# A change to a kernel

A Trainium2 kernel in raw Bass. Each change is traced through the code before it is run; then its result is given, and at the end why.

## The inputs

From the reference program:

~~~python
D_MODEL = 1024
BATCH = 1
SEQ = 1024
DEPTH = 2
DEC_BATCH = 1
DEC_SEQ = 32
PAST_LEN = 1024
CHUNK = 64
Q_BLOCK = 128
N_EVEN = (DEPTH + 1) // 2
N_ODD = DEPTH // 2
MLA_HEADS = 8
MLA_Q_LORA = 256
MLA_KV_LORA = 128
MLA_NOPE = 64
MLA_ROPE = 32
MLA_V = 64
ROPE_THETA = 10000.0
MLA_SCALE = (MLA_NOPE + MLA_ROPE) ** -0.5
SWA_HEADS = 8
SWA_KV_HEADS = 2
SWA_HD = 64
WINDOW = 128
WINDOW_CHUNKS = WINDOW // CHUNK
SWA_SCALE = SWA_HD ** -0.5
DSA_HEADS = 8
DSA_KV_HEADS = 2
DSA_HD = 128
IDX_HEADS = 8
IDX_DIM = 64
TOPK_MAX = 256
DSA_SCALE = DSA_HD ** -0.5
IDX_W_SCALE = (IDX_HEADS * IDX_DIM) ** -0.5
EVEN_IN = MLA_Q_LORA + MLA_KV_LORA + MLA_ROPE + (SWA_HEADS + 2 * SWA_KV_HEADS) * SWA_HD
EVEN_OUT = MLA_HEADS * MLA_V + SWA_HEADS * SWA_HD
ODD_IN = (DSA_HEADS + 2 * DSA_KV_HEADS) * DSA_HD + IDX_HEADS * IDX_DIM + IDX_DIM + IDX_HEADS
ODD_OUT = DSA_HEADS * DSA_HD
D_FF = 2816
CONV_W = 3
REL_BUCKETS = 32
REL_MAX_DIST = 1024
REL_HEADS = 8
LN_EPS = 1e-5
~~~

The reference program's inputs, by name, type and shape:

~~~text
x_prompt: float32 [1, 1024, 1024]
x_sample: float32 [1, 32, 1024]
cache_mla_latent: float32 [1, 1, 1024, 128]
cache_mla_kpe: float32 [1, 1, 1024, 32]
cache_swa_k: float32 [1, 1, 128, 2, 64]
cache_swa_v: float32 [1, 1, 128, 2, 64]
cache_dsa_k: float32 [1, 1, 1024, 2, 128]
cache_dsa_v: float32 [1, 1, 1024, 2, 128]
cache_dsa_idx_k: float32 [1, 1, 1024, 64]
state_ffn_conv: float32 [2, 1, 2, 5632]
c_prompt: float32 [1, 1024]
c_sample: float32 [1, 1024]
rel_bias: float32 [32, 8]
w_ada: float32 [2, 1024, 6144]
b_ada: float32 [2, 6144]
ln_mix_g: float32 [2, 1024]
ln_mix_b: float32 [2, 1024]
ln_ffn_g: float32 [2, 1024]
ln_ffn_b: float32 [2, 1024]
w_in_even: float32 [1, 1024, 1184]
g_q_lora: float32 [1, 256]
g_kv_lora: float32 [1, 128]
w_uq: float32 [1, 256, 768]
w_ukv: float32 [1, 128, 1024]
swa_sinks: float32 [1, 8]
w_out_even: float32 [1, 1024, 1024]
w_in_odd: float32 [1, 1024, 2120]
w_out_odd: float32 [1, 1024, 1024]
ffn_w_in: float32 [2, 1024, 5632]
ffn_conv_w: float32 [2, 3, 5632]
ffn_conv_b: float32 [2, 5632]
ffn_w_out: float32 [2, 2816, 1024]
~~~

## The kernel

This version passes the check below. Parts that the changes do not touch are left out, as marked.

~~~python
from contextlib import ExitStack, contextmanager
import numpy as np
import concourse.bass as bass
from concourse import mybir
F32 = mybir.dt.float32
F32R = mybir.dt.float32r
ALU = mybir.AluOpType
ACT = mybir.ActivationFunctionType
AX = mybir.AxisListType
P = 128
D = 1024
KT = D // P
TP, TS = 1024, 32
N = TP + TS
NTOK = 3
# ... lines 16 to 35 left out
EVEN_W = 1216
# ... lines 37 to 39 left out
class Chain:
    def __init__(self, eng, sem):
        self.eng, self.sem, self.n, self.extra = eng, sem, 0, 0
# ... lines 43 to 45 left out
    def issue(self, ins):
        ins.then_inc(self.sem, 1)
        self.n += 1
    def wait(self, standing=None):
        self.eng.wait_ge(self.sem, self.extra + self.n)
# ... lines 51 to 53 left out
    def loop(self, rounds, per, first=0):
        with self.eng.Fori(first, rounds) as i:
# ... lines 56 to 61 left out
class Machine:
    def __init__(self, nc, ctx, dram):
        self.nc, self.ctx, self.d, self.held = nc, ctx, dram, []
        sb = self.sb
        self.xT = sb("xT", [P, KT, N])
# ... lines 67 to 81 left out
    def sem(self, name):
        self.held.append(self.nc.alloc_semaphore(name=name))
        return self.held[-1]
# ... lines 85 to 100 left out
def down_stage(m, tag, wd, rhs, layer, part, ctx):
# ... lines 102 to 107 left out
    loaded = [m.sem(f"wd{tag}_loaded{u}") for u in range(2)]
    names = ("w_hi", "w_lo", "x_hi", "x_lo", "ready", "added", "scaled", "turns")
    S = {n: m.sem(f"down{tag}_{n}") for n in names}
# ... lines 111 to 113 left out
    with nc.Block() as block:
        @block.sync
        def _(sp):
            for u in range(2):
                sp.dma_start(raw[:, u], wd[u]).then_inc(loaded[u], 16)
            with sp.Fori(1, ROUNDS) as i:
                for u in range(2):
                    sp.wait_ge(S["w_lo"], i * 2 + (u - 1))
                    sp.dma_start(raw[:, u], wd[bass.ds(i * 2 + u, 1)]
                                 .rearrange("a p k m -> (a p) k m")).then_inc(loaded[u], 16)
        @block.gpsimd
        def _(pool):
            def high(i, u):
                pool.wait_ge(loaded[u], i * 16 + 16)
                if not isinstance(i, int):
                    pool.wait_ge(S["ready"], i * BANKS + (u - 1) * NTOK)
                    pool.sem_inc(S["turns"], 1)
# ... lines 131 to 133 left out
            with pool.Fori(1, ROUNDS) as i:
# ... lines 135 to 137 left out
        def _(act):
            for k in range(KT):
                nc.scalar.activation(xh[:, k], rhs[:, k], ACT.Copy).then_inc(S["x_hi"], 1)
            for k in range(KT):
                nc.scalar.activation(m.xT[:, k], m.xT[:, k], ACT.Copy, scale=ALPHA).then_inc(S["scaled"], 1)
        @block.tensor
        def _(pe):
# ... lines 145 to 160 left out
            with pe.Fori(1, ROUNDS) as i:
                tiles(i, False)
        @block.vector
        def _(dve):
# ... lines 165 to 167 left out
            def tiles(i, last):
                for u in range(2):
                    for t in range(NTOK):
                        bank = u * NTOK + t
                        dve.wait_ge(S["ready"], i * BANKS + (bank + 1))
                        for s, c0, cn in segments(t):
                            x = m.xT[:, bass.ds(i * 2 + u, 1), t * NT + c0:t * NT + c0 + cn] \
                                .rearrange("p a n -> p (a n)")
                            g = m.mods[:, bass.ds(i * 2 + (gate + u), 1), s:s + 1].rearrange("p a n -> p (a n)")
                            ins = nc.vector.scalar_tensor_tensor(x, ps[:, bank, c0:c0 + cn], g, x, ALU.mult, ALU.add)
# ... lines 178 to 186 left out
            with dve.Fori(0, ROUNDS - 1) as i:
                tiles(i, False)
            tiles(ROUNDS - 1, True)
def norm_stage(m, layer, part, split=None, final=False, ahead=()):
# ... lines 191 to 194 left out
    S = {n: m.sem(f"ln{tag}_{n}") for n in names}
    base = 48 * (layer + part) + 24 * (1 - part)
    SHARE = 4
    with ExitStack() as c:
        rs = m.sb("rs" + tag, [P, N], c)
        cols = [slice(t * NT, (t + 1) * NT) for t in range(NTOK)]
        with nc.Block() as block:
            @block.tensor
            def _(pe):
                for t in range(NTOK):
                    for k in range(KT):
                        mm = nc.tensor.matmul(ps[:, t, 0:NT], m.ones[:], m.xT[:, k, cols[t]],
# ... lines 207 to 215 left out
            def _(act):
                for t in range(NTOK):
                    act.wait_ge(S["centred"], t + 1)
                    nc.scalar.activation(m.hT[:, :, cols[t]], m.xT[:, :, cols[t]], ACT.Square).then_inc(S["squared"], 1)
# ... lines 220 to 223 left out
                for t in range(NTOK):
                    for k in range(KT):
                        act.wait_ge(S["scaled"], t * KT + k + 1)
                        nc.scalar.activation(m.xT[:, k, cols[t]], m.xT[:, k, cols[t]], ACT.Identity,
# ... lines 228 to 233 left out
                    for k in range(SHARE):
                        for s, c0, cn in segments(t):
                            at = slice(t * NT + c0, t * NT + c0 + cn)
                            ins = nc.scalar.activation(m.hT[:, k, at], m.xT[:, k, at], ACT.Identity,
# ... lines 238 to 248 left out
            if split:
                @block.gpsimd
                def _(pool):
                    for tile, _, loaded, high, split_done in ahead:
                        if high is not None:
                            pool.wait_ge(loaded, 16)
                            nc.gpsimd.tensor_copy(high, tile).then_inc(split_done, 1)
                    low(pool, 0)
            if ahead:
                @block.sync
                def _(sp):
                    for tile, source, loaded, _, _ in ahead:
                        sp.dma_start(tile, source).then_inc(loaded, 16)
            @block.vector
            def _(dve):
                chain = Chain(dve, S["chain"])
                for t in range(NTOK):
                    dve.wait_ge(S["mean"], t + 1)
                    x = m.xT[:, :, cols[t]]
# ... lines 268 to 274 left out
                for t in range(NTOK):
                    dve.wait_ge(S["root"], t + 1)
                    for k in range(KT):
                        x = m.xT[:, k, cols[t]]
# ... lines 279 to 284 left out
                    for k in range(SHARE, KT):
                        dve.wait_ge(S["shifted"], t * KT + k + 1)
                        for s, c0, cn in segments(t):
                            at = slice(t * NT + c0, t * NT + c0 + cn)
                            ins = nc.vector.tensor_scalar(m.hT[:, k, at], m.xT[:, k, at],
# ... lines 290 to 296 left out
            if final:
                @block.sync
                def _(sp):
                    for t in range(NTOK):
                        sp.wait_ge(S["shifted"], (t + 1) * KT)
                        sp.dma_start(m.d["yT"][:, :, cols[t]], m.xT[:, :, cols[t]]).then_inc(S["stored"], 16)
                    sp.wait_ge(S["stored"], 16 * NTOK)
def wait(eng, sem, value):
    if not isinstance(value, int) or value > 0:
        eng.wait_ge(sem, value)
# ... lines 307 to 310 left out
class FfnPlan:
    PARTS = (6, 6, 5, 5)
    def __init__(self):
        self.items = []
        j = 0
        starts = [sum(self.PARTS[:f]) for f in range(4)]
# ... lines 317 to 335 left out
def ffn_stage(m, layer, hh, hl, ring, ctx):
# ... lines 337 to 346 left out
    raw, wh, wlo, loaded, w_hi = ring
# ... lines 348 to 350 left out
    names = ("w_lo", "u_ready", "u_moved", "down_ready", "added", "staged", "tap0", "tap2", "silu",
             "convolved", "gated", "kept", "zeroed", "scaled", "turns", "chain")
    S = {n: m.sem(f"ffn{layer}_{n}") for n in names}
    S["w_hi"] = w_hi
    def rounds(eng, kind, n, body, uniform):
# ... lines 356 to 361 left out
        elif count > first:
            with eng.Fori(first, count) as r:
                body(r)
    with nc.Block() as block:
        @block.sync
        def _(sp):
            for kind, j, n, f, tiles, downs in plan.walk():
                def body(r):
                    for b in range(2):
# ... lines 371 to 373 left out
                        wait(sp, S["w_lo"], i - 1)
# ... lines 375 to 384 left out
                        sp.dma_start(to, src).then_inc(loaded[b], 16)
                rounds(sp, kind, n, body, tiles > 0)
        @block.gpsimd
        def _(pool):
# ... lines 389 to 396 left out
            for item in plan.walk():
                kind, j, n, f, tiles, downs = item
                def body(r):
                    for b in range(2):
# ... lines 401 to 404 left out
                        pool.wait_ge(loaded[b], r * 16 + (8 * tiles + 16))
# ... lines 406 to 409 left out
                        pool.sem_inc(S["turns"], 1)
                        nc.gpsimd.tensor_copy(wh[:, b, 0:k], raw[:, b, 0:k]).then_inc(S["w_hi"], 1)
                    if kind == "up":
# ... lines 413 to 419 left out
                        pool.sem_inc(S["turns"], 1)
# ... lines 421 to 478 left out
        def _(act):
            for k in range(KT):
                nc.scalar.activation(m.xT[:, k], m.xT[:, k], ACT.Copy, scale=ALPHA).then_inc(S["scaled"], 1)
            act.wait_ge(S["zeroed"], 1)
            for kind, j, n, f, tiles, downs in plan.walk():
                if kind == "down":
                    continue
                def body(r):
                    at = j + r
                    act.wait_ge(S["staged"], at + 1)
                    for q in range(UNITS):
                        half, t = divmod(q, NTOK)
                        act.wait_ge(S["u_ready"], at * UNITS + (q + 1))
                        for s, c0, cn in segments(t):
                            to = t * NT + c0 + PAD * (s + 1)
                            ins = nc.scalar.activation(u_[:, half, to:to + cn], ps[:, q, c0:c0 + cn], ACT.Copy)
# ... lines 495 to 505 left out
        def _(dve):
# ... lines 507 to 515 left out
            for at_item, (kind, j, n, f, tiles, downs) in enumerate(items):
# ... lines 517 to 524 left out
                def up(r):
# ... lines 526 to 540 left out
                    for s, c0 in enumerate((TP, UW - PAD)):
                        to = m.convo[:, layer, at, 4 * s:4 * s + 4] if isinstance(r, int) else \
                            m.convo[:, layer, bass.ds(at, 1), 4 * s:4 * s + 4].rearrange("p a n -> p (a n)")
                        ins = nc.vector.tensor_copy(to.rearrange("p (h c) -> p h c", h=2), u_[:, :, c0:c0 + PAD])
# ... lines 545 to 560 left out
                def down(r):
                    for b in range(2):
                        following(r, b)
                        for t in range(NTOK):
                            bank = b * NTOK + t
                            dve.wait_ge(S["down_ready"], downs * (KT * NTOK) + r * UNITS + (bank + 1))
                            for s, c0, cn in segments(t):
                                cols = slice(t * NT + c0, t * NT + c0 + cn)
                                tile = r * 2 + b
                                if isinstance(r, int):
                                    x, g = m.xT[:, tile, cols], m.mods[:, gate + tile, s:s + 1]
                                else:
                                    x = m.xT[:, bass.ds(tile, 1), cols].rearrange("p a n -> p (a n)")
                                    g = m.mods[:, bass.ds(tile + gate, 1), s:s + 1].rearrange("p a n -> p (a n)")
                                ins = nc.vector.scalar_tensor_tensor(x, ps[:, bank, c0:c0 + cn], g, x, ALU.mult, ALU.add)
# ... lines 576 to 593 left out
class Keys:
    def __init__(self, q0, nq, key_tiles, sample=False, wide=False):
        self.q0, self.nq, self.tiles = q0, nq, key_tiles
        self.nk = sum(t[1] for t in key_tiles)
# ... lines 598 to 612 left out
SEL_AHEAD = (TOPK // 8 - sum(SEL_ROUNDS)) // 2
class Selection:
    def __init__(self, n, kb, buffers, units0):
# ... lines 616 to 618 left out
        self.chunks = [(a, min(kb.nk, a + width)) for a in range(0, kb.nk, width)]
        self.C = len(self.chunks)
def attention_stage(m, tag, blocks, kind, q_of, k_of, v_of, dv, rows, out_tile, bias_w=0, bias_of=None,
# ... lines 622 to 625 left out
    names = ("q_staged", "s_ready", "max_ready", "p_ready", "t_ready", "t_moved", "o_ready", "o_moved",
             "inv_ready", "chain", "turns") + ("pchain", "pool_turns") * bool(bias_w) + \
        ("mask_ready", "relu_free", "qi_staged") * bool(index)
    S = {n: m.sem(f"{tag}_{n}") for n in names}
# ... lines 630 to 632 left out
    with c:
# ... lines 634 to 673 left out
        def slots(eng, p, slot, chain=None, per=0, peel=False):
# ... lines 675 to 680 left out
            if first < 3:
                with chain.loop(3, per, first) if chain else eng.Fori(first, 3) as t:
# ... lines 683 to 696 left out
        def move(eng, p, t, u):
# ... lines 698 to 700 left out
            for g in range(p["G"]):
                eng.wait_ge(S["t_ready"], t_group(p, t, u) + (g + 1))
                if vector_moves:
                    eng.sem_inc(S["turns"], 1)
                bank = t_bank(p, t, u, g)
                part = kb.offsets[g * kb.per:(g + 1) * kb.per]
                at, full = g * kb.per * nq, sum(size == P for _, size, _ in part)
# ... lines 708 to 720 left out
        with nc.Block() as block:
            @block.gpsimd
            def _(pool):
# ... lines 724 to 736 left out
                for p in plan:
# ... lines 738 to 766 left out
                    if first < 4:
                        with chain.loop(4, per, int(first)) if chain else pool.Fori(int(first), 4) as t:
                            body(t)
            @block.tensor
            def _(pe):
# ... lines 772 to 812 left out
                def index_scores(p, h):
# ... lines 814 to 816 left out
                    for j, (a, b) in enumerate(s.chunks):
# ... lines 818 to 839 left out
            def _(act):
# ... lines 841 to 862 left out
                def index_relu(p, k):
                    for h in index_heads(p, k - 1):
# ... lines 865 to 867 left out
                        for j, (a, b) in enumerate(s.chunks):
# ... lines 869 to 893 left out
            def _(dve):
                chain = Chain(dve, S["chain"])
                def maxima(p, t, u):
# ... lines 897 to 902 left out
                    if bias_w:
# ... lines 904 to 906 left out
                        dve.sem_inc(S["turns"], 1)
# ... lines 908 to 923 left out
                    nq, n = p["kb"].nq, count(p, t, u)
                    dve.wait_ge(S["p_ready"], n + 1)
                    wait(dve, S["o_moved"], n - 1)
                    if sink:
                        chain.link(nc.vector.tensor_tensor(stat[0:nq, u, 2:3], stat[0:nq, u, 2:3],
                                                           stat[0:nq, u, 4:5], ALU.add))
                    nc.vector.reciprocal(stat[0:nq, u, 3:4], stat[0:nq, u, 2:3]).then_inc(S["inv_ready"], 1)
                def select(s, k):
                    sc = s.score[0:s.kb.nq, 0:s.kb.nk]
                    for n in range(2 * k):
                        chain.issue(nc.vector.match_replace(sc, best[0:s.kb.nq], sc, TAKEN) if n % 2 else
                                    nc.vector.max(best[0:s.kb.nq], sc))
                        yield n
                        chain.wait(S["turns"])
                def mask(s):
                    sc = s.score[0:s.kb.nq, 0:s.kb.nk]
                    ins = nc.vector.tensor_scalar(sc, sc, TAKEN / 2, NEG, ALU.is_gt, ALU.mult)
                    if not s.kb.sample:
                        chain.link(ins)
                        ins = nc.vector.memset(s.score[0:CHUNK, s.kb.nk - CHUNK:s.kb.nk], NEG)
                    ins.then_inc(S["mask_ready"], 1)
                def index_sum(p, k, i):
                    s = p["index"]
                    h, j = index_heads(p, k - 1)[i // s.C], i % s.C
                    g, kb, nq, (a, b) = i_group(p, h), s.kb, s.kb.nq, s.chunks[j]
                    if h == j == 0:
                        wait(dve, S["q_staged"], p["pair"])
                    dve.wait_ge(S["t_moved"], g + j + 1)
                    wi = index["w"][0:nq, kb.q0 // P, h:h + 1]
                    sc, src = s.score[0:nq, a:b], relu[0:nq, h % 2, a:b]
                    if h == 0:
                        ins = nc.vector.tensor_scalar(sc, src, wi, None, ALU.mult)
                    else:
                        dve.wait_ge(S["relu_free"], s.units0 + (h - 1) * s.C + j + 1)
                        ins = nc.vector.scalar_tensor_tensor(sc, src, wi, sc, ALU.mult, ALU.add)
                    ins.then_inc(S["relu_free"], 1)
                def summed(s):
                    dve.wait_ge(S["relu_free"], s.units0 + 8 * s.C)
                    if not s.kb.sample:
                        chain.link(nc.vector.memset(s.score[0:CHUNK, s.kb.nk - CHUNK:s.kb.nk], NEG))
                def slot(p, t, u):
                    at = after(p, t, u, 1)
                    if at:
                        maxima(*at)
                    if vector_moves:
                        move(dve, p, t, u)
                        if p["prev"] and isinstance(t, int) and (t, u) == (3, 0):
                            outputs_moved(dve, p["prev"], p["O_prev"])
                    inverse(p, t, u)
                    if index:
                        k = 2 * t + u
                        pieces = len(index_heads(p, k - 1)) * p["C"]
                        rounds = SEL_ROUNDS[k] if p["select"] and k < 6 else 0
                        early = max(0, pieces - 2 * rounds)
                        for i in range(early):
                            index_sum(p, k, i)
                        if rounds:
                            for n in select(p["select"], rounds):
                                if n >= 2 * rounds - (pieces - early):
                                    index_sum(p, k, pieces - 2 * rounds + n)
                        if p["index"] and k == 5:
                            summed(p["index"])
                        if p["index"] and k >= 6:
                            for _ in select(p["index"], SEL_AHEAD):
                                pass
                maxima(plan[0], 0, 0)
                for p in plan:
                    per = 3 if sink else 1 if bias_w else int(not p["kb"].sample)
                    slots(dve, p, lambda t, u: slot(p, t, u), chain, 2 * per)
                    if p["select"]:
                        mask(p["select"])
                    slot(p, 3, 0)
                    slot(p, 3, 1)
                if vector_moves:
                    outputs_moved(dve, last, last["end"])
def entry_stage(m, lat, kpe, cq, rope, qs, ks, vs, R):
    nc, d, ps = m.nc, m.d, m.ps
    with ExitStack() as c:
        CW = 512
        CHUNKS = 96 * P // CW
# ... lines 1004 to 1009 stand in the diff
        rows = m.sb("modrows", [P, 2, CW], c)
        rot = m.sb("rot", [P, N], c)
        bada = m.sb("bada", [P, 96, 2], c)
        cT = m.sb("cT", [P, KT, 2], c)
        csT = m.sb("csT", [P, KT, 2], c)
        rel = m.sb("rel", [32, HEADS], c)
        onehot = rope[0:32].rearrange("p a n -> p (a n)")[:, 0:REL_LEN]
        relrow = kpe[0:HEADS, 0:REL_LEN]
        loaded = [m.sem(f"wada_loaded{i}") for i in range(NB)]
        names = ("par_loaded", "c_loaded", "rel_loaded", "x_loaded", "we_loaded", "caches_loaded", "later_loaded", "c_silu", "half_done",
                 "rowed", "turned", "mods_out", "rows_zeroed", "rel_mm", "rel_ev", "rel_stored", "h_ready",
                 "e_ready", "e_moved", "e_roped")
        S = {n: m.sem(n) for n in names}
        params = [(m.ident, "ident"), (bada, "bada")]
        later = [(m.lnp, "lnp"), (m.convp, "convp"), (m.convs, "convs"), (m.sinks, "sinks"), (m.gq, "gq"), (m.ones, "ones")]
        caches = [(lat[:, TP:TP + PAST], "c_lat"), (kpe[R, TP:TP + PAST], "c_kpe"),
                  (ks[:, TP:TP + P], "c_swak"), (vs[:, 8], "c_swav"), (rope[R], "rope")]
        tiles = [("cq", 0, 0), ("cq", 1, 128), ("lat", 0, 256), ("ks", 0, 384)] + \
                [("qs", t, 512 + P * t) for t in range(4)]
        units = [(n, i, c0, t) for n, i, c0 in tiles for t in range(NTOK)]
# ... lines 1030 to 1044 stand in the diff
        assert chunks == CHUNKS
        with nc.Block() as block:
            @block.sync
# ... lines 1048 to 1054 stand in the diff
                                     .rearrange("a p k m -> (a p) k m")).then_inc(loaded[u], 16)
            @block.scalar
            def _(act):
                act.dma_start(cT[:], d["cT"]).then_inc(S["c_loaded"], 16)
                act.dma_start(onehot, d["onehot"]).then_inc(S["rel_loaded"], 16)
                act.dma_start(rel[:], d["rel_bias"]).then_inc(S["rel_loaded"], 16)
                for tile, name in params:
                    act.dma_start(tile[:], d[name]).then_inc(S["par_loaded"], 16)
                act.wait_ge(S["c_loaded"], 16)
                nc.scalar.activation(csT[:], cT[:], ACT.Silu).then_inc(S["c_silu"], 1)
                act.wait_ge(S["rel_ev"], 1)
                act.dma_start(m.biasd, spread(relrow, P)).then_inc(S["rel_stored"], 16)
                act.wait_ge(S["rows_zeroed"], 1)
                def chunk(n):
                    g, at = n // 2, slice(32 * (n % 2), 32 * (n % 2) + 2)
                    if g >= 2:
                        act.wait_ge(S["turned"], g - 1)
                    act.wait_ge(S["half_done"], 2 * n + 2)
                    nc.scalar.activation(rows[at, g % 2], ps[at, UB + n % 2], ACT.Copy).then_inc(S["rowed"], 1)
                def unit(q):
                    name, i, _, t = units[q]
                    if name == "kr":
                        return
                    act.wait_ge(S["e_ready"], q + 1)
                    bank = q % UB
                    if name == "v":
                        rows_ = P if i < 8 else TS
                        pieces = [(vs[0:rows_, i if i < 8 else 9], ps[0:rows_, bank, 0:P])]
                    elif name in ("cq", "qs"):
                        pieces = [((cq if name == "cq" else qs)[:, i, t * NT:(t + 1) * NT], ps[:, bank, 0:NT])]
                    else:
                        tile, start = (lat, TP + PAST) if name == "lat" else (ks, TP + P)
                        pieces = [(tile[:, t * NT + c0:t * NT + c0 + cn] if s == 0 else tile[:, start:start + cn],
                                   ps[:, bank, c0:c0 + cn]) for s, c0, cn in segments(t)]
                    for to, src in pieces:
                        ins = nc.scalar.activation(to, src, ACT.Copy, scale=SWA_SCALE if name == "qs" else 1.0)
                    ins.then_inc(S["e_moved"], 1)
# ... lines 1092 to 1102 stand in the diff
                            for tile, name in later:
                                act.dma_start(tile[:], d[name]).then_inc(S["later_loaded"], 16)
                    elif kind == "unit":
                        unit(n)
                act.wait_ge(S["rel_stored"], 16)
                act.wait_ge(S["later_loaded"], 16 * len(later))
            @block.tensor
            def _(pe):
                pe.wait_ge(S["rel_loaded"], 32)
                for q in range(3):
                    n0, n1 = q * 512, min(REL_LEN, (q + 1) * 512)
                    mm = nc.tensor.matmul(ps[0:HEADS, q, 0:n1 - n0], rel[:], onehot[:, n0:n1],
                                          start=True, stop=True)
                mm.then_inc(S["rel_mm"], 1)
                pe.wait_ge(S["c_silu"], 1)
                def chunk(n):
                    if n >= 2:
                        pe.wait_ge(S["rowed"], n - 1)
                    at = slice(32 * (n % 2), 32 * (n % 2) + 2)
                    for f in range(2):
                        u = (2 * n + f) % NB
                        pe.wait_ge(loaded[u], 16 * ((2 * n + f) // NB + 1))
                        for k in range(HK):
                            mm = nc.tensor.matmul(ps[at, UB + n % 2], csT[:, f * HK + k], wada[:, u, k],
                                                  start=f == k == 0, stop=f == 1 and k == HK - 1)
                        mm.then_inc(S["half_done"], 1)
                def turn(g):
                    if g == 0:
                        pe.wait_ge(S["par_loaded"], 16 * len(params))
                    else:
                        pe.wait_ge(S["mods_out"], g)
                    pe.wait_ge(S["rowed"], 2 * g + 2)
                    for j in range(TILES):
                        mm = nc.tensor.matmul(ps[:, 7, P * j:P * (j + 1)], rows[:, g % 2, P * j:P * (j + 1)], m.ident[:],
                                              start=True, stop=True)
                    mm.then_inc(S["turned"], 1)
                def unit(q):
# ... lines 1140 to 1146 stand in the diff
                        pe.wait_ge(S["e_moved"], q - UB + 1)
                    bank = q % UB
                    for k in range(KT):
                        if q == 0:
                            pe.wait_ge(S["h_ready"], k + 1)
                        if name == "v":
                            n = P if i < 8 else TS
                            to, w, x = ps[0:n, bank, 0:P], m.hT[:, k, i * P:i * P + n], we[:, k, c0:c0 + P]
                        else:
                            x = m.hT[:, k, t * NT:(t + 1) * NT]
                            to, w = (ps[R, bank, 0:NT], we[:, k, c0:c0 + 32]) if name == "kr" else \
                                (ps[:, bank, 0:NT], we[:, k, c0:c0 + P])
                        mm = nc.tensor.matmul(to, w, x, start=k == 0, stop=k == KT - 1)
                    mm.then_inc(S["e_ready"], 1)
                for kind, n in order:
                    dict(chunk=chunk, turn=turn, unit=unit)[kind](n)
            @block.vector
            def _(dve):
                nc.vector.memset(rows[:], 0.0).then_inc(S["rows_zeroed"], 1)
                nc.vector.memset(m.negs[:], TAKEN)
                dve.wait_ge(S["rel_mm"], 1)
                flat = ps[0:HEADS, 0:3, :].rearrange("p a b -> p (a b)")
                nc.vector.tensor_copy(relrow, flat[:, 0:REL_LEN]).then_inc(S["rel_ev"], 1)
                dve.wait_ge(S["par_loaded"], 16 * len(params))
                def turn(g):
                    dve.wait_ge(S["turned"], g + 1)
                    pick = lambda t: t[:, 8 * g:8 * g + 8].rearrange("p (q j) s -> p q j s", q=2)
                    src = ps[:, 7].rearrange("p (j q s) -> p q j s", j=TILES, q=4)[:, 0:2, :, 0:2]
                    for q in range(2):
                        if g % 3 == 1:
                            ins = nc.vector.scalar_tensor_tensor(pick(m.mods)[:, q], src[:, q], 1.0, pick(bada)[:, q],
                                                                 ALU.add, ALU.add)
                        else:
                            ins = nc.vector.tensor_tensor(pick(m.mods)[:, q], src[:, q], pick(bada)[:, q], ALU.add)
                    ins.then_inc(S["mods_out"], 1)
                    if g == 1:
                        dve.wait_ge(S["mods_out"], 2)
                        dve.wait_ge(S["x_loaded"], 16)
                        for k in range(KT):
                            for s, (a, b) in enumerate(SEQS):
                                ins = nc.vector.tensor_scalar(m.hT[:, k, a:b], m.xT[:, k, a:b], m.mods[:, 8 + k, s:s + 1],
                                                              m.mods[:, k, s:s + 1], ALU.mult, ALU.add)
                            ins.then_inc(S["h_ready"], 1)
                def unit(q):
                    name, j, _, t = units[q]
                    if name != "kr":
                        return
                    if q == rbase:
                        dve.wait_ge(S["caches_loaded"], 16 * len(caches))
                    dve.wait_ge(S["e_ready"], q + 1)
                    bank = q % UB
                    if j == 0:
                        for s, c0, cn in segments(t):
                            to = t * NT + c0 if s == 0 else TP + PAST
                            src = slice(t * NT + c0, t * NT + c0 + cn)
                            ins = nc.vector.tensor_tensor(kpe[R, to:to + cn], ps[R, bank, c0:c0 + cn],
                                                          rope[R, 0, src], ALU.mult)
                    else:
                        src = slice(t * NT, (t + 1) * NT)
                        ins = nc.vector.tensor_tensor(rot[R, src], ps[R, bank, 0:NT], rope[R, 1, src], ALU.mult)
                    ins.then_inc(S["e_roped"], 1)
                for kind, n in order:
                    if kind == "turn":
                        turn(n)
                    elif kind == "unit":
                        unit(n)
                dve.wait_ge(S["e_roped"], 2 * NTOK)
                nc.vector.tensor_tensor(kpe[R, 0:TP], kpe[R, 0:TP], rot[R, 0:TP], ALU.add)
                new = kpe[R, TP + PAST:NKEYS]
                nc.vector.tensor_tensor(new, new, rot[R, TP:N], ALU.add)
def latent_norms(m, lat, kpe, cq, ks, vs, btile, R):
    nc, d, ps = m.nc, m.d, m.ps
    with ExitStack() as c:
        sq = m.sb("sqe", [P, 3, N], c)
        rs = m.sb("rse", [P, 2, N], c)
        S = {n: m.sem("ln_e_" + n) for n in ("squared", "summed", "chain", "inv", "root", "normed", "out", "bias_loaded")}
        with nc.Block() as block:
            @block.sync
            def _(sp):
                sp.dma_start(btile[:], toeplitz(m, TP - P, 256)).then_inc(S["bias_loaded"], 16)
# ... lines 1227 to 1232 left out
                for i, (to, src) in enumerate(outs):
                    if i == len(outs) - 2:
                        sp.wait_ge(S["normed"], 1)
                    sp.dma_start(to, src).then_inc(S["out"], 16)
                sp.wait_ge(S["out"], 16 * len(outs))
# ... lines 1238 to 1276 left out
def even_mixer(m):
    nc, ps, d = m.nc, m.ps, m.d
    with ExitStack() as outer:
# ... lines 1280 to 1284 left out
        with ExitStack() as mid:
# ... lines 1286 to 1289 left out
            with ExitStack() as c:
                btile = m.sb("bswa", [P, HEADS, 256], c)
                latent_norms(m, lat, kpe, cq, ks, vs, btile, R)
                blocks = [Keys(b * P, P, [(c0 * P, P, c0) for c0 in range(max(0, b - 1), b + 1)]) for b in range(8)]
# ... lines 1294 to 1327 left out
def mla_up(m, part, q, kT, v, wq, wkv, cq, lat, kpe, rope, rot, R):
    nc, ps, d = m.nc, m.ps, m.d
    names = ("w_loaded", "q_ready", "q_moved", "q_rot", "chain", "k_ready", "k_moved")
    S = {n: m.sem(f"up{part}_{n}") for n in names}
    l0, nk = (0, TP) if part == 0 else (TP, N)
    chunks = [(a, min(nk, a + 512)) for a in range(0, nk, 512)]
    vt = 8 if part == 0 else 9
    nunits = HEADS * NTOK if part == 0 else 0
    kunits = HEADS * len(chunks)
    with nc.Block() as block:
        @block.sync
        def _(sp):
            sp.dma_start(wkv[:], d["wukv"]).then_inc(S["w_loaded"], 16)
            if part == 0:
                sp.dma_start(wq[:], d["wuq"]).then_inc(S["w_loaded"], 16)
        @block.tensor
        def _(pe):
# ... lines 1345 to 1356 left out
            def key(n):
# ... lines 1358 to 1360 left out
                if n < kunits:
                    h, ci = divmod(n, len(chunks))
                    a, b = chunks[ci]
# ... lines 1364 to 1377 left out
        def _(act):
# ... lines 1379 to 1384 left out
            def key(n):
                act.wait_ge(S["k_ready"], n + 1)
                bank = 4 + n % 4
                if n < kunits:
                    h, ci = divmod(n, len(chunks))
                    a, b = chunks[ci]
# ... lines 1391 to 1415 left out
def odd_mixer(m):
    nc, ps, d = m.nc, m.ps, m.d
    with ExitStack() as outer:
        qd = m.sb("qd", [P, HEADS, N], outer)
        with ExitStack() as inner:
# ... lines 1421 to 1425 left out
            with ExitStack() as c:
# ... lines 1427 to 1429 left out
                with ExitStack() as cv:
                    wv = m.sb("wov", [P, KT, VW], cv)
                    m.recycle()
                    wv_loaded = m.sem("wov_loaded")
# ... lines 1434 to 1441 left out
            sels, units = {}, 0
            for b, kb in enumerate(prompt + [sample]):
                if kb.nk > TOPK:
                    sels[b] = Selection(len(sels), kb, scores, units)
                    units += 8 * len(sels[b].chunks)
            for part in range(2):
                with ExitStack() as c:
                    bl, cl = m.sem(f"bdsa_loaded{part}"), m.sem(f"dsa_cache_loaded{part}")
# ... lines 1450 to 1454 left out
                    with nc.Block() as block:
                        @block.sync
                        def _(sp):
                            sp.dma_start(btile[0:rows, :, 0:width], toeplitz(m, j0, width, rows)).then_inc(bl, 16)
                            sp.wait_ge(bl, 16)
# ... lines 1460 to 1476 left out
def odd_values(m, h, wv, loaded, v, wi):
    nc, ps = m.nc, m.ps
    ready, moved = m.sem("v_ready"), m.sem("v_moved")
    with nc.Block() as block:
        @block.tensor
        def _(pe):
            pe.wait_ge(loaded, 16)
# ... lines 1484 to 1499 left out
def odd_tiles(m, hh, hl, qd, kd, ki, qi, v):
    nc, ps, d = m.nc, m.ps, m.d
    with ExitStack() as c:
# ... lines 1503 to 1505 left out
        S = {n: m.sem("o_" + n) for n in ("w_hi", "w_lo", "ready", "moved", "c_loaded", "out")}
        loaded = [m.sem(f"wo_loaded{u}") for u in range(2)]
        with nc.Block() as block:
            @block.sync
            def _(sp):
                for j in range(ODD_TILES):
                    if j >= 2:
                        sp.wait_ge(S["w_lo"], j - 1)
                    sp.dma_start(raw[:, j % 2], d["wo"][j]).then_inc(loaded[j % 2], 16)
                sp.wait_ge(S["moved"], NTOK * ODD_TILES)
# ... lines 1516 to 1518 left out
                for to, src in outs:
                    sp.dma_start(to, src).then_inc(S["out"], 16)
                sp.wait_ge(S["out"], 16 * len(outs))
            @block.gpsimd
            def _(pool):
                for j in range(ODD_TILES):
                    pool.wait_ge(loaded[j % 2], 16 * (j // 2 + 1))
# ... lines 1526 to 1548 left out
            def _(act):
                for to in (ki[0:64, TP:TP + PAST], ki[64:P, TP:TP + PAST]):
                    act.dma_start(to, d["c_idx"]).then_inc(S["c_loaded"], 16)
                for j in range(ODD_TILES):
                    for t in range(NTOK):
# ... lines 1554 to 1559 left out
                        else:
                            pieces = [(ki[:, t * NT + c0:t * NT + c0 + cn] if s == 0 else ki[:, TP + PAST:NKEYS], c0, cn)
                                      for s, c0, cn in segments(t)]
                        for to, c0, cn in pieces:
                            ins = nc.scalar.activation(to, ps[:, n % 6, c0:c0 + cn], ACT.Copy,
                                                       scale=DSA_SCALE if j < 8 else 1.0)
                        ins.then_inc(S["moved"], 1)
                act.wait_ge(S["c_loaded"], 32)
def ffn_with_norms(m, layer):
    with ExitStack() as c:
# ... lines 1570 to 1575 left out
        loaded, w_hi = [m.sem(f"w{layer}_loaded{b}") for b in range(2)], m.sem(f"w{layer}_hi")
        with ExitStack() as scratch:
            m.hT = m.sb(f"h_ffn{layer}", [P, KT, N], scratch)
            norm_stage(m, layer, 0, split=(hh, hl),
                       ahead=[(raw[:, b], m.d["wfi"][layer, 0, :, b], loaded[b], wh[:, b], w_hi) for b in range(2)])
        ffn_stage(m, layer, hh, hl, (raw, wh, wlo, loaded, w_hi), c)
def build_program(nc, dram):
    with ExitStack() as ctx:
# ... lines 1584 to 1593 left out
        stored = m.sem("conv_stored")
        with nc.Block() as block:
            @block.sync
            def _(sp):
                sp.dma_start(dram["convo"], m.convo[:]).then_inc(stored, 16)
                sp.wait_ge(stored, 16)
# ... lines 1600 to 1620 left out
def kernel(**inputs):
# ... lines 1622 to 1625 left out
    a["xT"] = np.concatenate([i["x_prompt"][0], i["x_sample"][0]]).T.reshape(KT, P, N).transpose(1, 0, 2)
    a["cT"] = np.stack([i["c_prompt"][0], i["c_sample"][0]]).T.reshape(KT, P, 2).transpose(1, 0, 2)
    wada = i["w_ada"].reshape(2, 2, KT // 2, P, 12, 512)
    a["wada"] = wada.transpose(0, 4, 1, 3, 2, 5).reshape(48, P, KT // 2, 512)
# ... lines 1630 to 1637 left out
    a["we"] = i["w_in_even"][0][:, cols].reshape(KT, P, EVEN_W).transpose(1, 0, 2)
# ... lines 1639 to 1683 left out
~~~

## The check

Each version is built for the chip and then run in the instruction-level simulator with its race detector on. The run must end, and the outputs must be finite and agree with the reference within bounds. A version can fail by a data race, a semaphore race, a deadlock, NaN or inf, wrong values, a read of memory that it has not written, or a refusal by the build. The simulator fills memory that was never written with NaN and refuses most reads of bytes that still belong to an earlier tile. The race detector takes semaphore waits and drains, with what follows from them, as order. Queue order serves between TensorE's matmuls and transposes, except in the row-tile case below; on another engine it does not order a compute instruction's write after an earlier compute instruction's read, whatever the distance. It also counts as data races, when nothing orders them, two engines on one PSUM bank and 32-partition quadrant, reads included; two matmuls from different row tiles of one tiling mode into one bank and quadrant; and two Pool instructions in which different Q7 cores both read or both write the same 16 partitions, the cores being counted from each operand's start partition. A wait on an engine's compute instruction covers its earlier compute instructions. Most reads of SBUF or PSUM bytes last written under another tensor's name are refused, padding included.

## Change 1, to the kernel above

~~~diff
--- before.py
+++ after.py
@@ -1004,6 +1004,7 @@
         TILES = CW // P
         NB = 3
         HK = KT // 2
+        WE_PARTS = ((0, 512), (512, 1024), (1024, EVEN_W))
         UB = 5
         we = m.sb("we", [P, KT, EVEN_W], c)
         wada = m.sb("wada", [P, NB, HK, CW], c)
@@ -1030,15 +1031,14 @@
         units += [("v", i, 1024, 0) for i in range(9)]
         rbase = len(units)
         units += [("kr", j, 1152 + 32 * j, t) for j in range(2) for t in range(NTOK)]
-        order = [("chunk", 0), ("chunk", 1), ("turn", 0), ("chunk", 2), ("chunk", 3), ("turn", 1), ("chunk", 4),
-                 ("chunk", 5)]
-        chunks, turns = 6, 2
+        order = [("chunk", 0), ("chunk", 1), ("turn", 0), ("chunk", 2), ("chunk", 3), ("turn", 1)]
+        chunks, turns = 4, 2
         for q in range(len(units)):
             order.append(("unit", q))
             if 2 * turns + 2 <= chunks:
                 order.append(("turn", turns))
                 turns += 1
-            if q % 2 and chunks < CHUNKS:
+            if (q % 2 or q == 0) and chunks < CHUNKS:
                 order.append(("chunk", chunks))
                 chunks += 1
         order += [("turn", g) for g in range(turns, CHUNKS // 2)]
@@ -1048,7 +1048,14 @@
             def _(sp):
                 for u in range(NB):
                     sp.dma_start(wada[:, u], d["wada"][u]).then_inc(loaded[u], 16)
-                with sp.Fori(1, 2 * CHUNKS // NB) as i:
+                for n in range(NB, 3 * NB):
+                    if n == 8:
+                        sp.dma_start(m.xT[:], d["xT"]).then_inc(S["x_loaded"], 16)
+                        for c0, c1 in WE_PARTS:
+                            sp.dma_start(we[:, :, c0:c1], d["we"][:, :, c0:c1]).then_inc(S["we_loaded"], 16)
+                    sp.wait_ge(S["half_done"], n - NB + 1)
+                    sp.dma_start(wada[:, n % NB], d["wada"][n]).then_inc(loaded[n % NB], 16)
+                with sp.Fori(3, 2 * CHUNKS // NB) as i:
                     for u in range(NB):
                         sp.wait_ge(S["half_done"], i * NB + (u - NB + 1))
                         sp.dma_start(wada[:, u], d["wada"][bass.ds(i * NB + u, 1)]
@@ -1092,11 +1099,6 @@
                 for kind, n in order:
                     if kind == "chunk":
                         chunk(n)
-                        if n == 1:
-                            act.dma_start(m.xT[:], d["xT"]).then_inc(S["x_loaded"], 16)
-                        if n == 2:
-                            for k in range(KT):
-                                act.dma_start(we[:, k], d["we"][:, k]).then_inc(S["we_loaded"], 16)
                         if n == 4:
                             for tile, name in caches:
                                 act.dma_start(tile, d[name]).then_inc(S["caches_loaded"], 16)
@@ -1140,7 +1142,7 @@
                     name, i, c0, t = units[q]
                     if q == 0:
                         pe.wait_ge(S["rel_ev"], 1)
-                        pe.wait_ge(S["we_loaded"], 16 * KT)
+                    pe.wait_ge(S["we_loaded"], 16 * sum(a <= c0 for a, _ in WE_PARTS))
                     if q >= UB + rbase:
                         pe.wait_ge(S["e_roped"], q - UB - rbase + 1)
                     elif q >= UB:
~~~

### Trace

1. The hunks, in order.
- Hunk 1 adds `WE_PARTS = ((0, 512), (512, 1024), (1024, EVEN_W))`, three column ranges of `we`. No tile changes shape.
- Hunk 2 shortens the head of `order` to chunks 0 to 3 and turns 0, 1, sets `chunks, turns = 4, 2`, and adds a chunk after unit 0. It touches `half_done`, `rowed`, `turned`, `mods_out` and banks 5, 6, 7.
- Hunk 3 unrolls `wada` loads 3 to 8 on SP, starts the `Fori` at 3, and at `n == 8` issues the `xT` load (`x_loaded`) and three `we` loads (`we_loaded`).
- Hunk 4 removes the `xT` load and eight `we[:, k]` loads from the ScalarE queue. No wait goes with them.
- Hunk 5 replaces `wait_ge(S["we_loaded"], 16 * KT)` at unit 0 with a per-unit wait of `16 * sum(a <= c0 ...)`.

2. Does `assert chunks == CHUNKS` hold? `CHUNKS = 96 * 128 // 512 = 24`. `tiles` has 8 entries, so 24 units; 9 `v` units give `rbase = 33`; 6 `kr` units give 39, q = 0 to 38. Chunks are added at q = 0 and at the 19 odd q from 1 to 37. That makes 4 + 20 = 24, with chunk 23 added at q = 37. The count agrees with the constant.

3. The order by hand. The head is followed by unit 0 (6 <= 4 false), chunk 4; unit 1 (6 <= 5 false), chunk 5; unit 2, turn 2; unit 3 (8 <= 6 false), chunk 6; unit 5, chunk 7; unit 6, turn 3. In the middle, turn g follows the unit after chunk 2g+1, and chunk 2g+2 comes one unit later. At the end chunk 23 follows unit 37, and after unit 38 the test 24 <= 24 adds turn 11. Is any wait placed before its increment? ScalarE chunk n waits `turned >= n // 2 - 1`; chunk 6 needs turn 1, chunk 23 needs `turned >= 10`, that is turn 9, both earlier in `order`. TensorE turn g waits `rowed >= 2g + 2`, and chunks 0 to 2g+1 precede it. All three engines walk the same list, so these waits point backward.

4. The `wada` ring. Load n writes slot `n % 3` after `half_done >= n - 2`. For n = 3 the wait is 1: half 0, the reader of slot 0, is complete. For n = 8 the wait is 6, half 5, slot 2. The loop at i = 3, u = 0 waits 7 and loads index 9 into slot 0, last read by half 6. The loop ends at i = 15, u = 2, index 47, wait 45. Loads 0 to 47 each occur once, and `loaded[u]` counts as before: half 9 waits `16 * (9 // 3 + 1) = 64`, the fourth load of slot 0. One load per slot semaphore is in flight, because the reader sits between two loads.

5. Can the new place of the `xT` and `we` loads deadlock? They are issued after the wait for n = 7, `half_done >= 5`. That needs half 4, the first half of chunk 2, which needs `wada` load 4 and turn 0. None of these needs `x_loaded` or `we_loaded`. VectorE waits `x_loaded >= 16` in turn 1, and TensorE waits for `we_loaded` in unit 0, both later. Load 8 waits `half_done >= 6`, the end of chunk 2, and is consumed by chunk 4, after unit 0. No cycle forms.

6. `x_loaded` has one DMA and one wait for 16, so the read of `m.xT` by `tensor_scalar` in turn 1 is ordered. The queue changes from ScalarE to SP; both are HWDGE queues and the printed lines add no cast. In the printed part of `entry_stage` nothing touches `m.xT` or `we` before these loads, so the write has no earlier reader to respect.

7. Shapes of the `we` parts. The source `d["we"][:, :, c0:c1]` and the destination are [128, 8, 512], [128, 8, 512] and [128, 8, 192], with a contiguous last dimension. Each has 128 x 8 runs, 64 per DMA engine, far from the descriptor limit. Together they cover columns 0 to 1215 for all k. The build has nothing to refuse here.

8. The wait values in TensorE `unit`. For c0 = 0, 128, 256, 384 (units 0 to 11) only a = 0 satisfies `a <= c0`, so the wait is 16. For c0 = 512, 640, 768, 896 (units 12 to 23) it is 32. For c0 = 1024 (`v`) and 1152, 1184 (`kr`) it is 48. Each unit's columns lie inside one part: 384 + 128 = 512, 896 + 128 = 1024, 1184 + 32 = 1216. The wait for 48 is the full total of three DMAs and means all have landed.

9. Does `we_loaded >= 16` mean that part 0 has landed? The three `sp.dma_start(we[:, :, c0:c1], ...).then_inc(S["we_loaded"], 16)` are issued back to back, with no wait between them, on one semaphore. The Trainium skill, page "DMA: Bandwidth & Descriptors", states that each DMA engine posts its own +1, that completion is not first-in first-out per issuing engine, and that when two DMAs in flight share a semaphore, a wait for a partial multiple of 16 can pass on the later DMA's early increments while the earlier one is unfinished. Here 16 can be made of, for example, eight fast engines that have each posted for parts 0 and 1, while eight slow engines still write part 0. The value 32 is mixed in the same way. The old wait was `16 * KT = 128`, the total of eight DMAs, which only all increments together could reach.

10. Does another line close it? Unit 0 also waits `rel_ev >= 1` and `h_ready >= k + 1`. `rel_ev` follows the bias copy and has no link to `we`. `h_ready` follows `x_loaded >= 16`, the DMA issued before the `we` parts, and its completion says nothing about later DMAs. `loaded[2]` for load 8 is first waited on in chunk 4, after unit 0. No wait stands between the three issues, so their increments are unordered against the wait for 16. The matmul reading `we[:, k, 0:128]` in unit 0 rests on that wait alone.

11. The remaining places. The `caches` loads at chunk 4 now follow unit 0 on ScalarE. `rope[R]` may overlap `onehot` in `rope[0:32]`, and `kpe[R, TP:TP + PAST]` may overlap `relrow`; the value of `R` is left out. ScalarE has by then waited on `rel_ev`, which follows the matmul reads of `onehot`. The read of `relrow` by the `biasd` DMA is waited on only at the end, in the printed lines, as before the change. The cache columns `lat[:, TP:TP + PAST]` and `ks[:, TP:TP + P]` are disjoint from what the units write. Banks 0 to 4 are still guarded by `e_moved` and `e_roped`.

12. Weighing. Counts, ring, shapes and wait order hold. The one fault is the wait `we_loaded >= 16` in unit 0, which increments from three concurrent DMAs can meet; it is present on every schedule, since the three are always issued together. The unordered read of `we` is its consequence and comes after the wait. The forecast is a semaphore race reported on `we_loaded` at unit 0.

Verdict before the run: it fails with a semaphore race (chance of passing: 7 in 100).

### Result

The version failed with a semaphore race.

~~~text
SemaphoreRace: PE (I-330) waits for semaphore $107 we_loaded >= 16, which can be met by SP (I-66) (incremented it to 16) and also by SP (I-68) (incremented it to 48): on hardware the wait may pass after either.
~~~

## Trying a fix

Steps 9 and 10 found this: I-330 is TensorE's wait for `we_loaded >= 16`; SP's I-66 and I-68 are the first and third `we` loads, nominally reaching 16 and 48. Each load needs its own semaphore; SP waits between them would also delay the `wada` ring.

~~~diff
--- before.py
+++ after.py
@@ -1018,5 +1018,6 @@
         relrow = kpe[0:HEADS, 0:REL_LEN]
         loaded = [m.sem(f"wada_loaded{i}") for i in range(NB)]
-        names = ("par_loaded", "c_loaded", "rel_loaded", "x_loaded", "we_loaded", "caches_loaded", "later_loaded", "c_silu", "half_done",
+        we_loaded = [m.sem(f"we_loaded{i}") for i in range(len(WE_PARTS))]
+        names = ("par_loaded", "c_loaded", "rel_loaded", "x_loaded", "caches_loaded", "later_loaded", "c_silu", "half_done",
                  "rowed", "turned", "mods_out", "rows_zeroed", "rel_mm", "rel_ev", "rel_stored", "h_ready",
                  "e_ready", "e_moved", "e_roped")
@@ -1052,6 +1053,6 @@
                     if n == 8:
                         sp.dma_start(m.xT[:], d["xT"]).then_inc(S["x_loaded"], 16)
-                        for c0, c1 in WE_PARTS:
-                            sp.dma_start(we[:, :, c0:c1], d["we"][:, :, c0:c1]).then_inc(S["we_loaded"], 16)
+                        for (c0, c1), part_loaded in zip(WE_PARTS, we_loaded):
+                            sp.dma_start(we[:, :, c0:c1], d["we"][:, :, c0:c1]).then_inc(part_loaded, 16)
                     sp.wait_ge(S["half_done"], n - NB + 1)
                     sp.dma_start(wada[:, n % NB], d["wada"][n]).then_inc(loaded[n % NB], 16)
@@ -1143,5 +1144,5 @@
                     if q == 0:
                         pe.wait_ge(S["rel_ev"], 1)
-                    pe.wait_ge(S["we_loaded"], 16 * sum(a <= c0 for a, _ in WE_PARTS))
+                    pe.wait_ge(we_loaded[sum(a <= c0 for a, _ in WE_PARTS) - 1], 16)
                     if q >= UB + rbase:
                         pe.wait_ge(S["e_roped"], q - UB - rbase + 1)
~~~

Each part semaphore receives one DMA's 16 and is waited on for 16, so no other load can meet the wait. The index is 0 for units 0 to 11, 1 for 12 to 23 and 2 from 24 on, matching the columns read. Two more semaphores are taken, which the limit likely allows. A fault hidden behind the first, perhaps in the reordered cache loads or chunks, remains the main risk. Chance of passing: 88 in 100.

The patched version passed the check.

The run confirms that one semaphore per part removes the reported race and that no further fault was hidden behind it, as far as the check sees; the patched version was not run on a chip. The patch cures the fault and keeps the split, the order and the SP queue. The wait of a unit of a later part no longer counts the earlier parts, but TensorE has already waited for those in its earlier units. A semaphore for each load was not the only cure: a wait for the full 48 in unit 0 would be sound too, but would give up the split wait. The patch takes two more semaphores; that the limit allows them was a guess, now borne out.

## Why change 1 failed

The rule that decides the case is that, among DMAs that each add 16 to one semaphore, an increment which a wait does not count races with it, unless it is ordered after the wait or after the increments that the wait counts. The message names such an increment, that of I-68, and the page that step 9 names tells how it can fill the count. Before the change, waiting for the total of all eight loads protected these lines. A chip would be exposed too: that page reports stale data from such sharing on trn2, so unit 0's matmuls could read `we[:, k, c0:c0 + P]` before it lands (not run).

The trace in hindsight. The trace's forecast was right. Step 9 decided it, with the values from step 8. The message names only the wait first issued in unit 0, so the mixed wait for 32 from unit 12 on is not reported; the patched version removes it too. Step 12, which calls the wait in unit 0 the one fault, leaves that wait out. Step 11 rested on left-out lines, the value of `R`, and left open the late wait on the `biasd` read of `relrow`. The patch leaves those lines alone and the patched version passed, which settles the doubt for the checker only.

To carry over. When several DMAs are in flight together and a reader waits for less than their total, check whether they share a semaphore. While they are unordered, of the values of a shared semaphore only the full total shows that a given one has landed, so give one awaited alone its own semaphore, or issue the later ones after a wait for it.
